# A change to a kernel

A Trainium2 kernel in Tile for eight cores. Each change is traced through the code before it is run; then its result is given, and at the end why.

## The inputs

From the reference program:

~~~python
D_MODEL = 2048
BATCH = 1
SEQ = 256
DEPTH = 1
DIFF_WIDTH = D_MODEL // 2
SB_WIDTH = D_MODEL - DIFF_WIDTH
DIFF_QK_DIM = 64
DIFF_V_DIM = 2 * DIFF_QK_DIM
DIFF_HEADS = DIFF_WIDTH // DIFF_V_DIM
SB_HEAD_DIM = 128
SB_HEADS = SB_WIDTH // SB_HEAD_DIM
D_FF = 4 * D_MODEL
ROPE_THETA = 500000.0
ROPE_FRACTION_DEN = 4
BLOCK_Q = 128
NORM_EPS = 1e-6
NEG_INF = -1e30
PROJ_SPLITS = (
    2 * DIFF_HEADS * DIFF_QK_DIM,
    2 * DIFF_HEADS * DIFF_QK_DIM,
    DIFF_HEADS * DIFF_V_DIM,
    SB_HEADS * SB_HEAD_DIM,
    SB_HEADS * SB_HEAD_DIM,
    SB_HEADS * SB_HEAD_DIM,
)
PROJ_WIDTH = sum(PROJ_SPLITS)
kernel_name = "hymba_diff_stickbreaking_hybrid"
_first_inputs = setup_float32
_narrow_inputs = setup_float32
~~~

The reference program's inputs, by name, type and shape, before any split over the cores:

~~~text
x: bfloat16 [1, 256, 2048]
ln1: bfloat16 [1, 2048]
w_in: bfloat16 [1, 2048, 6144]
lambda_q1: bfloat16 [1, 64]
lambda_k1: bfloat16 [1, 64]
lambda_q2: bfloat16 [1, 64]
lambda_k2: bfloat16 [1, 64]
diff_head_norm: bfloat16 [1, 128]
sb_head_norm: bfloat16 [1, 128]
w_out: bfloat16 [1, 2048, 2048]
ln2: bfloat16 [1, 2048]
w_mlp_in: bfloat16 [1, 2048, 8192]
w_mlp_out: bfloat16 [1, 8192, 2048]
ln_f: bfloat16 [2048]
~~~

## The kernel

This version passes the check below.

~~~python
import math
import numpy as np
import ml_dtypes
import concourse.bass as bass
from concourse import mybir
BF = mybir.dt.bfloat16
F32 = mybir.dt.float32
ACT = mybir.ActivationFunctionType
ALU = mybir.AluOpType
AX = mybir.AxisListType
NEG = -1e30
THETA = 500000.0
def input_shard_spec():
    every = ("core_a", "core_b", "hbm")
    return {
        "x": (None, None, every),
        "ln1": (None, every),
        "ln2": (None, every),
        "w_in": (None, None, every),
        "w_out": (None, None, every),
        "w_mlp_in": (None, None, every),
        "w_mlp_out": (None, every, None),
    }
def _tables():
    i = np.arange(128)
    cols = {}
    parts = []
    def put(name, a):
        start = sum(p.shape[1] for p in parts)
        parts.append(np.asarray(a, np.float32).reshape(128, -1))
        cols[name] = (start, start + parts[-1].shape[1])
    perm = np.zeros((128, 128))
    for u in (0, 64):
        for a in range(8):
            perm[u + a + 8, u + a] = 1
            perm[u + a, u + a + 8] = 1
    inv = THETA ** (-np.arange(0, 16, 2, dtype=np.float64) / 16)
    trig = {}
    for t in range(2):
        pos = np.arange(128) + 128 * t
        ang = pos[None, :] * inv[:, None]
        c = np.ones((128, 128))
        s = np.zeros((128, 128))
        for u in (0, 64):
            c[u : u + 8] = np.cos(ang)
            c[u + 8 : u + 16] = np.cos(ang)
            s[u : u + 8] = -np.sin(ang)
            s[u + 8 : u + 16] = np.sin(ang)
        trig[f"cos{t}"], trig[f"sin{t}"] = c, s
    for nm in ("cos0", "cos1", "sin0", "sin1"):
        put(nm, trig[nm])
    put("perm", perm)
    wide = np.zeros((128, 136))
    wide[i, (i % 16) * 8 + 7] = 1
    put("wide", wide)
    put("comb", (i[:, None] // 8 == i[None, :] // 8) * 1.0)
    for nm in ("ident", "mdiff", "msb", "later"):
        start = max(b for _, b in cols.values())
        cols[nm] = (start, start + 128)
    return np.concatenate(parts, 1).astype(ml_dtypes.bfloat16), cols
def _slot_table():
    rows = []
    for pid in range(8):
        rows.append([(8 * n + pid) // 6 for n in (1, 2, 4, 5, 0, 3)] + [((pid * 3 + i) % 4) * 2 for i in range(3)] + [0])
    return np.asarray(rows, np.int32)
def kernel(tc, ins, outs):
    nc = tc.nc
    out = outs[0][0]
    x, w_in, w_out = ins["x"][0], ins["w_in"][0], ins["w_out"][0]
    w1, w2 = ins["w_mlp_in"][0], ins["w_mlp_out"][0]
    table, cols = _tables()
    ncol = max(b for _, b in cols.values())
    cos_end, rot, ntab = cols["cos1"][1], cols["perm"][1], table.shape[1]
    slot_dram = nc.inline_tensor(_slot_table(), name="slot_table")
    rot_dram = nc.inline_tensor(np.concatenate([table[0:16, :rot], table[64:80, :rot]]), name="rotary_table")
    const_dram = nc.inline_tensor(np.ascontiguousarray(table[:, rot:]), name="const_table")
    E = mybir.EngineType
    with (
        tc.sbuf_pool(name="sb", bufs=1) as sb,
        tc.psum_pool(name="ps", bufs=4) as ps,
        tc.manual_schedule(),
    ):
        def T(name, shape, dt=BF):
            return sb.tile(shape, dt, name=name)
        def acc(name):
            return ps.tile([128, 512], F32, name=name, tag="acc")
        def att(name, dt=F32):
            return ps.tile([128, 512 if dt == F32 else 1024], dt, name=name, tag="att")
        const = T("const", [128, ncol])
        def C(name):
            a, b = cols[name]
            return const[:, a:b]
        ident = C("ident")
        xs = T("xs", [128, 2, 256])
        win = T("win", [128, 16, 768])
        wo = T("wo", [128, 16, 256])
        wm1 = T("wm1", [128, 16, 1024])
        wm2 = T("wm2", [128, 8, 2048])
        vecA = T("vecA", [2, 128])
        vecB = T("vecB", [8, 128])
        lnf = T("lnf", [128, 256])
        paced = []
        def load(dst, src, window=5):
            d = nc.sync.dma_start(out=dst, in_=src)
            if len(paced) >= window:
                tc.add_manual_dep(
                    d.ins,
                    paced[-window].ins.name,
                    mybir.DependencyInfo(mybir.DependencyClass.Sync, mybir.DependencyReason.DATA),
                    reason="bounded queue of weight loads",
                )
            paced.append(d)
        ones16 = T("ones16", [128, 128])
        nc.vector.memset(ones16[:], 1.0)
        nc.gpsimd.affine_select(
            out=ident, in_=ones16[:], pattern=[[-1, 128]], compare_op=ALU.is_equal, fill=0.0, base=0, channel_multiplier=1
        )
        nc.vector.memset(vecB[:], 0.0)
        nc.vector.memset(const[:, 0:cos_end], 1.0)
        nc.vector.memset(const[:, cos_end:rot], 0.0)
        korder = (*range(0, 16, 2), *range(1, 16, 2))
        win_v = w_in.rearrange("(k p) c -> p k c", p=128)
        nc.scalar.dma_start(out=win[:, korder[0]], in_=win_v[:, korder[0]])
        nc.scalar.preload_act_table_set("natural_log_exp_and_others")
        nc.sync.dma_start(out=xs[:], in_=x.rearrange("(t p) c -> p t c", p=128))
        nc.sync.dma_start(out=vecA[:], in_=ins["ln1"][0].rearrange("(c p) -> c p", p=128))
        for n, k in enumerate(korder):
            if n:
                load(win[:, k], win_v[:, k], 4 if n < 8 else 7)
            if n == 6:
                for i, nm in enumerate(("lambda_q1", "lambda_k1", "lambda_q2", "lambda_k2")):
                    nc.sync.dma_start(out=vecB[4 + i : 5 + i, 0:64], in_=ins[nm][:, :])
        def later_loads():
            for u in range(2):
                yield const[64 * u : 64 * u + 16, 0:rot], rot_dram[16 * u : 16 * u + 16, :]
            wo_v = w_out.rearrange("(k p) c -> p k c", p=128)
            for a in (8, 0):
                for k0, k1 in ((0, 3), (3, 6), (6, 8)):
                    yield wo[:, a + k0 : a + k1], wo_v[:, a + k0 : a + k1]
            w1_v = w1.rearrange("(k p) c -> p k c", p=128)
            for k in range(0, 16, 2):
                yield wm1[:, k, 0:768], w1_v[:, k, 0:768]
            for c, ks in ((0, (1, 3, 7, 11, 15)), (512, (1, 5, 9, 13))):
                for k in ks:
                    end = k + 1 if c == 0 and k in (1, 15) else k + 3
                    yield wm1[:, k:end:2, c : c + 512], w1_v[:, k:end:2, c : c + 512]
            for k in (0, 8):
                yield wm1[:, k : k + 7 : 2, 768:1024], w1_v[:, k : k + 7 : 2, 768:1024]
            yield const[:, rot:ntab], const_dram[:, :]
            w2_v = w2.rearrange("(k p) c -> p k c", p=128)
            for c0, c1 in ((0, 768), (768, 1536), (1536, 2048)):
                for k in range(8):
                    yield wm2[:, k, c0:c1], w2_v[:, k, c0:c1]
        rest = later_loads()
        gate = []
        def loads(n):
            for _ in range(n):
                nxt = next(rest, None)
                if nxt is None:
                    return
                load(*nxt, 8)
                if gate:
                    tc.add_manual_dep(
                        paced[-1].ins,
                        gate.pop().ins.name,
                        mybir.DependencyInfo(mybir.DependencyClass.Sync, mybir.DependencyReason.DATA),
                        reason="let the exchange into the DMA queues first",
                    )
        def hold(inst):
            gate[:] = [inst]
            return inst
        kc = T("kc", [128, 4], F32)
        nc.vector.memset(kc[:, 0:1], 1e-6)
        nc.vector.memset(kc[:, 1:2], 1.0)
        eps, one = kc[:, 0:1], kc[:, 1:2]
        ones32 = T("ones32", [128, 128], F32)
        nc.vector.memset(ones32[:], 1.0)
        warm_in = T("warm_in", [128, 256])
        nc.vector.memset(warm_in[:], 0.0)
        ident32 = T("ident32", [128, 128], F32)
        comb32 = T("comb32", [128, 128], F32)
        xsend = [T(f"xsend{t}", [128, 256 + 2 * t]) for t in range(2)]
        xr0 = [T(f"xr0{m}", [128, 8, 128]) for m in range(2)]
        xr1 = T("xr1", [128, 8, 258])
        ssq = T("ssq", [128, 2], F32)
        ssr = T("ssr", [128, 8, 2], F32)
        send = [T(f"send{t}", [128, 8, 128]) for t in range(2)]
        recv = [T(f"recv{t}", [128, 8, 128]) for t in range(2)]
        mixs = [[T(f"mixs{t}{h}", [128, 128]) for h in range(2)] for t in range(2)]
        mixr = [[T(f"mixr{t}{h}", [128, 8, 128]) for h in range(2)] for t in range(2)]
        xgs = [[T(f"xgs{t}{m}", [128, 128]) for m in range(2)] for t in range(2)]
        xgr = [[T(f"xgr{t}{m}", [128, 8, 128]) for m in range(2)] for t in range(2)]
        ress = [T(f"ress{t}", [128, 8, 2, 16]) for t in range(2)]
        resr = [T(f"resr{t}", [128, 8, 2, 16]) for t in range(2)]
        pieces = [
            [(0, 512), (512, 512), (1024, 512), (1536, 512)],
            [(0, 512), (512, 512), (1024, 512), (1536, 256), (1792, 256)],
        ]
        rssA, rsrA = T("rssA", [128, 2048]), T("rsrA", [128, 8, 256])
        rss = [T(f"rss{q}", [128, n]) for q, (_, n) in enumerate(pieces[1])]
        rsr = [T(f"rsr{q}", [128, n]) for q, (_, n) in enumerate(pieces[1])]
        ys = [T(f"ys{t}", [128, 256]) for t in range(2)]
        yr = [T(f"yr{t}", [128, 8, 256]) for t in range(2)]
        qz = [T(f"qz{t}", [128, 2, 128]) for t in range(2)]
        shared = [*xr0, xr1, ssr, *recv, *mixr[0], *mixr[1], *xgr[0], *xgr[1], *resr, rsrA, *rsr, *yr]
        with tc.collective(
            replica_groups=[list(range(8))], shared_outs=[s[:] for s in shared], sems=len(shared) + 4
        ) as cc:
            sem_of = {id(s): cc.sems[n] for n, s in enumerate(shared)}
            def exchange(dst, src, rows=slice(None), **pattern):
                sem = sem_of[id(dst)]
                if rows.start:
                    sem = cc.sems[len(shared) + (rows.start // 32 if dst is yr[1] else 0)]
                inc = cc.remote_dma_broadcast_einops(dst[rows], src[rows], remote_sem=sem, **pattern)
                cc.wait_inc(sem, inc, acquire=[dst[rows]])
            def rsqrt(dst, src, scale, bias):
                nc.scalar.activation(dst, src, ACT.Ln, bias=bias, scale=scale)
                nc.scalar.activation(dst, dst, ACT.Exp, scale=-0.5)
            g1 = T("g1", [128, 2], F32)
            junk = T("junk", [128, 256])
            sc = 128.0**-0.5
            r1c = [T(f"r1c{t}", [128, 2], F32) for t in range(2)]
            r1b = [T(f"r1b{t}", [128, 128], F32) for t in range(2)]
            fc = [T(f"fc{t}", [128, 256], F32) for t in range(2)]
            fs_ = [T(f"fs{t}", [128, 256], F32) for t in range(2)]
            def warm(n):
                p = acc("warm")
                for _ in range(n):
                    nc.tensor.matmul(p[:, 0:256], lhsT=ones16[:], rhs=warm_in[:], start=True, stop=True)
            def stage_x():
                ptr = [att(f"ptr{t}", BF) for t in range(2)]
                for t in range(2):
                    for m in range(2):
                        nc.tensor.transpose(
                            ptr[t][:, m * 128 : m * 128 + 128], xs[:, t, m * 128 : m * 128 + 128], ident
                        )
                    if t == 0:
                        p = att("pg1")
                        nc.tensor.matmul(p[:, 0:2], lhsT=vecA[:], rhs=C("ident")[0:2, 0:2], start=True, stop=True)
                        nc.vector.tensor_copy(g1[:], p[:, 0:2])
                for t in range(2):
                    p = ptr[t]
                    nc.vector.tensor_scalar(xsend[t][:, 0:128], p[:, 0:128], g1[:, 0:1], None, ALU.mult)
                    nc.scalar.activation(xsend[t][:, 128:256], p[:, 128:256], ACT.Copy, scale=g1[:, 1:2])
                    if t == 0:
                        for m in range(2):
                            exchange(xr0[m], xsend[0][:, m * 128 : m * 128 + 128], repeat="R p f -> S p R f")
                    nc.scalar.activation(junk[:], xs[:, t], ACT.Square, accum_out=ssq[:, t : t + 1])
                exchange(ssr, ssq, repeat="R p t -> S p R t")
                nc.vector.tensor_copy(ident32[:], ident)
            def stage_x1():
                hold(nc.gpsimd.tensor_copy(xsend[1][:, 256:258], win[:, korder[12], 0:2]))
                exchange_x1()
            def exchange_x1():
                inc = cc.remote_dma_broadcast_einops(
                    xr1[:, :, 0:256], xsend[1][:, 0:256], remote_sem=sem_of[id(xr1)], repeat="R p f -> S p R f"
                )
                cc.wait_inc(sem_of[id(xr1)], inc, acquire=[xr1[:]])
            def stage_r():
                ss = T("ss", [128, 2], F32)
                nc.vector.tensor_reduce(ss[:], ssr[:].rearrange("p r t -> p t r"), AX.X, ALU.add)
                rsqrt(ss[:], ss[:], 1.0 / 2048, eps)
                p = att("pr1")
                for t in range(2):
                    nc.vector.tensor_copy(r1c[t][:, 0:1], ss[:, t : t + 1])
                    nc.vector.tensor_scalar(r1c[t][:, 1:2], ss[:, t : t + 1], sc, None, ALU.mult)
                    dg = T(f"dg{t}", [128, 128], F32)
                    nc.vector.tensor_scalar(dg[:], ident32[:], ss[:, t : t + 1], None, ALU.mult)
                    yield
                    nc.tensor.matmul(
                        p[:, t * 128 : t * 128 + 128],
                        lhsT=ones32[:],
                        rhs=dg[:],
                        start=(t == 0),
                        stop=True,
                        skip_group_check=True,
                    )
                for t in range(2):
                    nc.scalar.activation(r1b[t][:], p[:, t * 128 : t * 128 + 128], ACT.Copy)
            def stage_fold(t):
                eng = (nc.vector, nc.gpsimd)[t]
                for dst, tab in ((fc[t], f"cos{t}"), (fs_[t], f"sin{t}")):
                    eng.tensor_tensor(dst[:, 128:256], C(tab), r1b[t][:], ALU.mult)
                    eng.tensor_scalar(dst[:, 0:128], dst[:, 128:256], 0.125, None, ALU.mult)
            def proj(t):
                pa, pb = acc(f"ppa{t}"), acc(f"ppb{t}")
                def mm(k, j):
                    dst = (pa if j < 2 else pb)[:, (j - 2 * (j > 1)) * 128 : (j - 2 * (j > 1)) * 128 + 128]
                    nc.tensor.matmul(
                        dst,
                        lhsT=win[:, k, j * 128 : j * 128 + 128],
                        rhs=xr1[:, k // 2, (k % 2) * 128 : (k % 2) * 128 + 128] if t else xr0[k % 2][:, k // 2, :],
                        start=(k == korder[0] and j in (0, 2)),
                        stop=(k == korder[15]),
                        skip_group_check=True,
                    )
                last = 12 if t else 15
                for k in korder[:last]:
                    for j in range(6):
                        mm(k, j)
                    yield
                def evac(i):
                    src = pb[:, (i - 1) * 256 : i * 256] if i else pa[:, 0:256]
                    eng = "act" if i else "dve"
                    dst = send[t][:, bass.ds(slots[eng][f"pair{i}"], 2), :]
                    src = src.rearrange("p (a n) -> p a n", a=2)
                    if i:
                        d = nc.scalar.activation(dst, src, ACT.Copy)
                    else:
                        d = nc.vector.tensor_copy(dst, src)
                    if i:
                        for o in evacs[:1]:
                            tc.declare_no_dep(d.ins, o.ins, reason="different slots of the send buffer")
                    evacs.append(d)
                    return d
                evacs = []
                for i in range(3):
                    for k in korder[last:]:
                        for j in (2 * i, 2 * i + 1):
                            mm(k, j)
                    if i:
                        evac(i - 1)
                    yield
                hold(evac(2))
                m = nc.gpsimd.memset(mark[:], 0.0)
                for o in evacs[:1]:
                    tc.add_manual_dep(
                        m.ins,
                        o.ins.name,
                        mybir.DependencyInfo(mybir.DependencyClass.Sync, mybir.DependencyReason.DATA),
                        reason="pairs of the send buffer",
                    )
                yield
                exchange(recv[t], send[t], rearrange="R p S f -> S p R f")
            mark = T("mark", [1, 2])
            slots = {}
            columns = (1, 2, 4, 5, 0, 3, "pair0", "pair1", "pair2")
            def registers(name, engine, c0, c1):
                pid = nc.engines[engine].partition_id()
                _, vals = nc.values_load_multi_w_load_instructions(
                    slot_dram[bass.ds(pid, 1), c0:c1],
                    engines=[engine],
                    min_val=0,
                    max_val=7 if c0 < 4 else 6,
                    skip_runtime_bounds_check_because="every entry of the constant table is in range",
                )
                slots[name] = dict(zip(columns[c0:c1], vals))
            def got(t, s, eng="pe"):
                return recv[t][:, bass.ds(slots[eng][s], 1), :].squeeze(1)
            gB = T("gB", [128, 8], F32)
            lm = T("lm", [128, 8], F32)
            cf = T("cf", [128, 4], F32)
            eps_d = cf[:, 3:4]
            def load_vectors():
                nc.gpsimd.dma_start(out=vecB[0:2, :], in_=ins["ln2"][0].rearrange("(c p) -> c p", p=128))
                nc.gpsimd.dma_start(out=vecB[2:3, :], in_=ins["diff_head_norm"][:, :])
                nc.gpsimd.dma_start(out=vecB[3:4, :], in_=ins["sb_head_norm"][:, :])
            def clear():
                for t in range(2):
                    nc.gpsimd.memset(send[t][:], 0.0)
                    nc.gpsimd.memset(qz[t][:], 0.0)
                zeros = warm_in[:, 0:128]
                for nm, src, step, op, fill in (
                    ("msb", zeros, 1, ALU.is_gt, NEG),
                    ("later", ones16[:], -1, ALU.is_gt, 0.0),
                    ("mdiff", zeros, -1, ALU.is_ge, NEG),
                ):
                    nc.gpsimd.affine_select(
                        out=C(nm),
                        in_=src,
                        pattern=[[step, 128]],
                        compare_op=op,
                        fill=fill,
                        base=0,
                        channel_multiplier=-step,
                    )
            def stage_gains():
                p = att("pgB")
                nc.tensor.matmul(p[:, 0:8], lhsT=vecB[:], rhs=C("ident")[0:8, 0:8], start=True, stop=True)
                nc.vector.tensor_copy(gB[:], p[:, 0:8])
                nc.vector.tensor_scalar(gB[:, 2:3], gB[:, 2:3], 0.8, None, ALU.mult)
                nc.vector.tensor_tensor(lm[:, 0:1], gB[:, 4:5], gB[:, 5:6], ALU.mult)
                nc.vector.tensor_tensor(lm[:, 1:2], gB[:, 6:7], gB[:, 7:8], ALU.mult)
                yield
                p = att("plm")
                nc.tensor.matmul(p[:, 0:2], lhsT=ones32[:], rhs=lm[:, 0:2], start=True, stop=True)
                nc.scalar.activation(lm[:, 2:4], p[:, 0:2], ACT.Exp)
                nc.vector.scalar_tensor_tensor(lm[:, 4:5], lm[:, 3:4], -0.2, lm[:, 2:3], ALU.add, ALU.subtract)
                nc.vector.tensor_scalar(lm[:, 6:7], lm[:, 4:5], -1.0, 1.0, ALU.mult, ALU.max)
                nc.vector.tensor_tensor(lm[:, 6:7], lm[:, 6:7], lm[:, 4:5], ALU.max)
                nc.vector.reciprocal(cf[:, 0:1], lm[:, 6:7])
                nc.vector.tensor_tensor(cf[:, 1:2], lm[:, 4:5], cf[:, 0:1], ALU.mult)
                nc.scalar.activation(lm[:, 7:8], lm[:, 6:7], ACT.Ln)
                nc.vector.tensor_scalar(cf[:, 2:3], lm[:, 7:8], -2.0, math.log(3.4e38 / 128), ALU.mult, ALU.add)
                nc.vector.tensor_scalar(cf[:, 3:4], cf[:, 0:1], cf[:, 0:1], 1e-6, ALU.mult, ALU.mult)
                nc.vector.tensor_scalar(cf[:, 3:4], cf[:, 3:4], 1e-18, None, ALU.max)
            V = [T(f"V{t}", [128, 2, 128]) for t in range(2)]
            kr = [T(f"kr{t}", [128, 128]) for t in range(2)]
            def attention(t):
                nk = t + 1
                n128 = 128 * nk
                po = [None, None]
                def square(h):
                    sq = T(f"sq{t}{h}", [128, 128])
                    nc.scalar.activation(sq[:], po[h], ACT.Square)
                    return sq
                o2 = [T(f"o2{t}{h}", [128, 128], F32) for h in range(2)]
                def gained(h, gain):
                    nc.vector.tensor_scalar(o2[h][:], po[h], gain, None, ALU.mult)
                def head_norm(h, sq, gain):
                    pn = att(f"pn{t}{h}")
                    nc.tensor.matmul(pn[:, 0:128], lhsT=ones16[:], rhs=sq[:], start=True, stop=True)
                    rr = T(f"rr{t}{h}", [128, 128], F32)
                    ll = T(f"ll{t}{h}", [128, 128], F32)
                    if h:
                        gained(h, gain)
                    nc.scalar.activation(ll[:], pn[:, 0:128], ACT.Ln, bias=eps_d if h == 0 else eps, scale=1.0 / 128)
                    if h:
                        yield
                    nc.scalar.activation(rr[:], ll[:], ACT.Exp, scale=-0.5)
                    if h == 0:
                        yield
                        nc.vector.scalar_tensor_tensor(
                            o2[h][:], ll[:], cf[:, 2:3], o2[h][:], ALU.is_lt, ALU.mult
                        )
                    hold(nc.vector.tensor_tensor(mixs[t][h][:], o2[h][:], rr[:], ALU.mult))
                    exchange(mixr[t][h], mixs[t][h], repeat="R p f -> S p R f")
                qs = T(f"qs{t}", [128, 128])
                nc.vector.tensor_tensor(qs[:], got(t, 3, "dve"), r1b[t][:], ALU.mult)
                pr = att(f"prope{t}")
                for n in (1, 0):
                    nc.tensor.matmul(
                        pr[:, n * 128 : n * 128 + 128],
                        lhsT=C("perm"),
                        rhs=got(t, n),
                        start=(n == 1),
                        stop=True,
                        skip_group_check=True,
                    )
                t1 = sb.tile([128, 256], F32, name=f"t1{t}", tag="t1")
                t2 = sb.tile([128, 256], F32, name=f"t2{t}", tag="t2")
                nc.gpsimd.tensor_tensor(t2[:, 128:256], got(t, 1, "pool"), fc[t][:, 128:256], ALU.mult)
                nc.vector.tensor_tensor(t2[:, 0:128], got(t, 0, "dve"), fc[t][:, 0:128], ALU.mult)
                for sl in (slice(0, 128), slice(128, 256)):
                    nc.vector.tensor_tensor(t1[:, sl], pr[:, sl], fs_[t][:, sl], ALU.mult)
                for u, eng in ((1, nc.gpsimd), (0, nc.vector)):
                    sl = slice(64 * u, 64 * u + 64)
                    eng.tensor_tensor(qz[t][sl, u, :], t1[sl, 0:128], t2[sl, 0:128], ALU.add)
                nc.vector.tensor_tensor(kr[t][:], t1[:, 128:256], t2[:, 128:256], ALU.add)
                pz = att(f"pz{t}")
                for kt in range(nk):
                    dst = pz[:, kt * 128 : kt * 128 + 128]
                    if kt == t:
                        nc.tensor.matmul(
                            dst, lhsT=ident, rhs=C("msb"), start=(kt == 0), stop=False, skip_group_check=True
                        )
                    nc.tensor.matmul(
                        dst, lhsT=got(kt, 4), rhs=qs[:], start=(kt == 0 and t == 1), stop=True, skip_group_check=True
                    )
                pv = att(f"pv{t}", BF)
                for n, s in enumerate((2, 5)):
                    nc.tensor.transpose(pv[:, n * 128 : n * 128 + 128], got(t, s), ident)
                za = sb.tile([128, 256], F32, name=f"za{t}", tag="za")[:, 0:n128]
                ze = sb.tile([128, 256], F32, name=f"ze{t}", tag="ze")[:, 0:n128]
                zl = sb.tile([128, 256], F32, name=f"zl{t}", tag="zl")[:, 0:n128]
                zp = sb.tile([128, 256], F32, name=f"zp{t}", tag="zp")[:, 0:n128]
                zn = sb.tile([128, 256], F32, name=f"zn{t}", tag="zn")[:, 0:n128]
                kts = [slice(kt * 128, kt * 128 + 128) for kt in range(nk)]
                for kt in range(nk):
                    nc.scalar.activation(za[:, kts[kt]], pz[:, kts[kt]], ACT.Abs, scale=r1c[kt][:, 1:2])
                nc.scalar.activation(ze, za, ACT.Exp, scale=-1.0)
                for kt in range(nk):
                    nc.scalar.activation(zp[:, kts[kt]], pz[:, kts[kt]], ACT.Relu, scale=r1c[kt][:, 1:2])
                nc.scalar.activation(zl, ze, ACT.Ln, bias=one)
                nc.scalar.activation(
                    V[t][:].rearrange("p a b -> p (a b)"), pv[:, 0:256], ACT.Copy, scale=r1c[t][:, 0:1]
                )
                nc.gpsimd.tensor_tensor(zn, zp, za, ALU.subtract)
                nc.gpsimd.tensor_tensor(zn, zn, zl, ALU.subtract)
                yield
                pd = att(f"pd{t}")
                for u in range(2):
                    nc.tensor.matmul(
                        pd[:, u * n128 + t * 128 : u * n128 + t * 128 + 128],
                        lhsT=ident,
                        rhs=C("mdiff"),
                        start=(u == 0),
                        stop=False,
                        skip_group_check=True,
                    )
                for u in range(2):
                    for kt in range(nk):
                        nc.tensor.matmul(
                            pd[:, u * n128 + kt * 128 : u * n128 + kt * 128 + 128],
                            lhsT=qz[t][:, u, :],
                            rhs=kr[kt][:],
                            start=False,
                            stop=True,
                            skip_group_check=True,
                        )
                sm = T(f"sm{t}", [128, 8], F32)
                nc.vector.tensor_reduce(
                    sm[:, 0:2],
                    pd[:, 0 : 2 * n128].rearrange("p (u k) -> p u k", u=2),
                    AX.X,
                    ALU.max,
                    negate=True,
                )
                e = T(f"e{t}", [128, 2, n128], F32)
                sp = T(f"sp{t}", [128, n128])
                nc.vector.tensor_tensor(sp[:], zp, zl, ALU.add)
                for u in (1, 0):
                    nc.scalar.activation(
                        e[:, u, :],
                        pd[:, u * n128 : u * n128 + n128],
                        ACT.Exp,
                        bias=sm[:, u : u + 1],
                        accum_out=sm[:, 2 + u : 3 + u],
                    )
                yield
                pss = att(f"pss{t}")
                nc.tensor.matmul(
                    pss[:, 0:n128], lhsT=C("later"), rhs=sp[:], start=True, stop=(t == 0), skip_group_check=True
                )
                if t == 1:
                    nc.tensor.matmul(
                        pss[:, 0:128], lhsT=ones16[:], rhs=sp[:, 128:256], start=False, stop=True, skip_group_check=True
                    )
                nc.vector.reciprocal(sm[:, 5:6], sm[:, 3:4])
                nc.vector.tensor_tensor(zn, zn, pss[:, 0:n128], ALU.subtract)
                at = T(f"at{t}", [128, n128])
                nc.scalar.activation(at[:], zn, ACT.Exp)
                nc.vector.tensor_tensor(sm[:, 7:8], sm[:, 5:6], cf[:, 1:2], ALU.mult)
                nc.vector.reciprocal(sm[:, 4:5], sm[:, 2:3])
                nc.vector.tensor_scalar(e[:, 1, :], e[:, 1, :], sm[:, 7:8], None, ALU.mult)
                nc.vector.tensor_tensor(sm[:, 6:7], sm[:, 4:5], cf[:, 0:1], ALU.mult)
                w = T(f"w{t}", [128, n128])
                nc.vector.scalar_tensor_tensor(w[:], e[:, 0, :], sm[:, 6:7], e[:, 1, :], ALU.mult, ALU.add)
                yield
                p1_ = att(f"po{t}1")
                po[1] = p1_[:, 0:128]
                for kt in range(nk):
                    nc.tensor.matmul(
                        po[1],
                        lhsT=V[kt][:, 1, :],
                        rhs=at[:, kt * 128 : kt * 128 + 128],
                        start=(kt == 0),
                        stop=(kt == nk - 1),
                    )
                sq1 = square(1)
                yield
                pw = att(f"pw{t}", BF)
                wT = T(f"wT{t}", [128, n128])
                for kt in range(nk):
                    nc.tensor.transpose(pw[:, kt * 128 : kt * 128 + 128], w[:, kt * 128 : kt * 128 + 128], ident)
                nc.vector.tensor_copy(wT[:], pw[:, 0:n128])
                norm1 = head_norm(1, sq1, gB[:, 3:4])
                next(norm1)
                yield
                p0_ = att(f"po{t}0")
                po[0] = p0_[:, 0:128]
                for kt in range(nk):
                    nc.tensor.matmul(
                        po[0],
                        lhsT=V[kt][:, 0, :],
                        rhs=wT[:, kt * 128 : kt * 128 + 128],
                        start=(kt == 0),
                        stop=(kt == nk - 1),
                    )
                sq0 = square(0)
                gained(0, gB[:, 2:3])
                yield from norm1
                yield
                yield from head_norm(0, sq0, gB[:, 2:3])
                yield
            def stage_o(t):
                px = [acc(f"px{t}{m}") for m in range(2)]
                def head(h, m, r0=0, r1=8):
                    for r in range(r0, r1):
                        nc.tensor.matmul(
                            px[m][:, 0:128],
                            lhsT=wo[:, h * 8 + r, m * 128 : m * 128 + 128],
                            rhs=mixr[t][h][:, r, :],
                            start=False,
                            stop=(h == 0 and r == 7),
                        )
                for m in range(2):
                    nc.tensor.matmul(
                        px[m][:, 0:128], lhsT=xs[:, t, m * 128 : m * 128 + 128], rhs=ident, start=True, stop=False
                    )
                head(1, 0)
                head(1, 1, 0, 4)
                yield
                for m in range(2):
                    if m:
                        head(1, 1, 4, 8)
                    head(0, m)
                    if m == 0:
                        hold(nc.vector.tensor_scalar(xgs[t][0][:], px[m][:, 0:128], gB[:, 0:1], None, ALU.mult))
                    else:
                        hold(nc.scalar.activation(xgs[t][1][:], px[m][:, 0:128], ACT.Copy, scale=gB[:, 1:2]))
                    exchange(xgr[t][m], xgs[t][m], repeat="R p f -> S p R f")
                    yield
                for m in range(2):
                    nc.vector.tensor_copy(ress[t][:, :, m, :], px[m][:, 0:128].rearrange("p (s t) -> p s t", s=8))
                exchange(resr[t], ress[t], rearrange="R p S m t -> S p R m t")
            uT = [T(f"uT{t}", [128, 8, 128]) for t in range(2)]
            def m1(t):
                p = [acc(f"pm1{t}{f4}") for f4 in range(2)]
                def part(ff0, m):
                    for ff in (ff0, ff0 + 1):
                        if ff > ff0:
                            yield
                        for r in range(8):
                            nc.tensor.matmul(
                                p[ff // 4][:, (ff % 4) * 128 : (ff % 4) * 128 + 128],
                                lhsT=wm1[:, 2 * r + m, ff * 128 : ff * 128 + 128],
                                rhs=xgr[t][m][:, r, :],
                                start=(m == 0 and ff % 4 == 0 and r == 0),
                                stop=(m == 1 and r == 7),
                                skip_group_check=True,
                            )
                def done(f4):
                    ru = sb.tile([128, 512], F32, name=f"ru{t}{f4}", tag="ru")
                    nc.scalar.activation(ru[:], p[f4][:], ACT.Relu)
                    nc.vector.tensor_tensor(
                        uT[t][:, f4 * 4 : f4 * 4 + 4, :].rearrange("p a b -> p (a b)"), ru[:], ru[:], ALU.mult
                    )
                for ff0, m in ((0, 0), (2, 0), (4, 0), (0, 1), (2, 1), (4, 1), (6, 0), (6, 1)):
                    yield from part(ff0, m)
                    yield
                    if (ff0, m) == (2, 1):
                        done(0)
                        yield
                done(1)
                yield
            def m2(t):
                for q, (c0, n) in enumerate(pieces[t]):
                    p = acc(f"pm2{t}{q}")
                    for ff in range(8):
                        nc.tensor.matmul(
                            p[:, 0:n],
                            lhsT=uT[t][:, ff, :],
                            rhs=wm2[:, ff, c0 : c0 + n],
                            start=(ff == 0),
                            stop=(ff == 7),
                        )
                        if ff in (1, 3, 5):
                            yield
                    if t == 0:
                        nc.scalar.activation(rssA[:, c0 : c0 + n], p[:, 0:n], ACT.Copy)
                        if q == 3:
                            exchange(rsrA, rssA, rearrange="R (S t) (b f) -> S (t b) R f", sizes={"b": 8, "t": 16})
                    else:
                        nc.scalar.activation(rss[q][:], p[:, 0:n], ACT.Copy)
                        exchange(rsr[q], rss[q], rearrange="R (S t) f -> S (R t) f")
                    yield
            x1f = [T(f"x1f{t}", [128, 256], F32) for t in range(2)]
            xhl = T("xhl", [128, 2, 256])
            fst = T("fst", [128, 16], F32)
            def stage_res(t):
                xc = sb.tile([128, 2, 16, 8], BF, name=f"xc{t}", tag="xc")
                for m in range(2):
                    nc.gpsimd.tensor_copy(xc[:, m], resr[t][:, :, m, :].rearrange("p b t -> p t b"))
                yield
                p = att(f"px1{t}")
                for m in range(2):
                    nc.tensor.matmul(
                        p[:, m * 128 : m * 128 + 128],
                        lhsT=xc[:, m].rearrange("p t b -> p (t b)"),
                        rhs=ident,
                        start=(m == 0),
                        stop=True,
                        skip_group_check=True,
                    )
                nc.vector.tensor_copy(x1f[t][:], p[:, 0:256])
                s = fst[:, 8 * t : 8 * t + 1]
                nc.scalar.activation(junk[:, 0:256], x1f[t][:], ACT.Square, accum_out=s)
                yield
                p = att(f"pv1{t}")
                nc.tensor.matmul(p[:, 0:1], lhsT=comb32[:], rhs=s, start=True, stop=True)
                v = fst[:, 8 * t + 1 : 8 * t + 2]
                nc.vector.tensor_scalar(v, p[:, 0:1], 1.0 / 2048, 1e-6, ALU.mult, ALU.add)
                if t == 1:
                    nc.vector.tensor_scalar(xhl[:, 0], x1f[t][:], v, None, ALU.mult)
                    nc.vector.scalar_tensor_tensor(xhl[:, 1], x1f[t][:], v, xhl[:, 0], ALU.mult, ALU.subtract)
                nc.vector.reciprocal(v, v)
            out_v = out.rearrange("(h r t) (b f) -> h (t b) r f", h=2, r=8, b=8)
            def stage_f(t):
                v = fst[:, 8 * t + 1 : 8 * t + 2]
                s = fst[:, 8 * t + 2 : 8 * t + 3]
                yl = sb.tile([128, 256], F32, name=f"yl{t}", tag="yl")
                if t == 0:
                    xf = x1f[0]
                    nc.vector.tensor_reduce(yl[:], rsrA[:].rearrange("p r f -> p f r"), AX.X, ALU.add)
                    yield
                    nc.vector.scalar_tensor_tensor(xf[:], yl[:], v, xf[:], ALU.mult, ALU.add)
                    nc.scalar.activation(junk[:, 0:256], xf[:], ACT.Square, accum_out=s)
                    nc.vector.tensor_tensor(yl[:], xf[:], lnf[:], ALU.mult)
                else:
                    p = att(f"pf{t}")
                    a = cols["wide"][0]
                    for i in range(2):
                        nc.tensor.matmul(p[:, 0:256], lhsT=ident, rhs=xhl[:, i], start=(i == 0), stop=False)
                    for q, (c0, n) in enumerate(pieces[t]):
                        for c in range(0, n, 256):
                            b = (c0 + c) // 256
                            nc.tensor.matmul(
                                p[:, 0:256],
                                lhsT=const[:, a + 7 - b : a + 135 - b],
                                rhs=rsr[q][:, c : c + 256],
                                start=False,
                                stop=(b == 7),
                            )
                    nc.scalar.activation(junk[:, 0:256], p[:, 0:256], ACT.Square, scale=v, accum_out=s)
                    nc.vector.scalar_tensor_tensor(yl[:], p[:, 0:256], v, lnf[:], ALU.mult, ALU.mult)
                yield
                p2 = att(f"pf2{t}")
                nc.tensor.matmul(p2[:, 0:1], lhsT=comb32[:], rhs=s, start=True, stop=True)
                rf = fst[:, 8 * t + 3 : 8 * t + 4]
                rsqrt(rf, p2[:, 0:1], 1.0 / 2048, eps)
                nc.vector.tensor_scalar(ys[t][:], yl[:], rf, None, ALU.mult)
                rows = 32 if t else 64
                for i in range(128 // rows):
                    part = slice(rows * i, rows * i + rows)
                    exchange(yr[t], ys[t], part, repeat="R p f -> S p R f")
                    (nc.scalar if t and i % 2 else nc.sync).dma_start(out=out_v[t, part], in_=yr[t][part])
                    yield
            def run(g, n=10**6):
                for _ in range(n):
                    if next(g, StopIteration) is StopIteration:
                        return
            registers("pe", E.PE, 0, 5)
            warm(1)
            registers("dve", E.DVE, 4, 7)
            load_vectors()
            stage_x()
            warm(11)
            registers("act", E.Activation, 7, 9)
            registers("pool", E.Pool, 0, 1)
            clear()
            p0, p1 = proj(0), proj(1)
            run(p0, 5)
            rs = stage_r()
            run(rs, 1)
            run(p0, 1)
            run(rs)
            gains = stage_gains()
            run(gains, 1)
            run(p0, 3)
            run(gains)
            run(p0, 2)
            stage_x1()
            loads(4)
            run(p0)
            loads(11)
            stage_fold(0)
            a0, a1 = attention(0), attention(1)
            o0, o1 = stage_o(0), stage_o(1)
            m1a, m1b, m2a, m2b = m1(0), m1(1), m2(0), m2(1)
            res0, res1 = stage_res(0), stage_res(1)
            run(p1, 5)
            run(a0, 1)
            stage_fold(1)
            for n in (1, 2, 2, 1):
                run(p1, n)
                run(a0, 1)
            run(a0, 1)
            run(p1, 1)
            run(a0)
            loads(1)
            run(p1)
            loads(1)
            run(o0, 3)
            loads(8)
            run(a1, 1)
            run(m1a, 1)
            run(a1, 1)
            run(m1a, 2)
            run(a1, 1)
            run(m1a, 2)
            run(a1, 1)
            run(o0)
            run(m1a, 1)
            run(a1, 1)
            run(m1a, 1)
            run(a1, 1)
            loads(2)
            run(m1a, 1)
            run(a1, 1)
            run(m1a, 1)
            run(a1)
            loads(2)
            run(m1a, 3)
            run(o1, 1)
            run(m1a, 1)
            run(o1, 2)
            loads(100)
            run(m1a)
            run(o1)
            nc.gpsimd.tensor_copy(comb32[:], C("comb"))
            nc.gpsimd.dma_start(
                out=lnf[:],
                in_=ins["ln_f"].rearrange("(b f) -> b f", b=8).unsqueeze(0).to_broadcast([16, 8, 256]),
            )
            run(m1b, 6)
            for _ in range(3):
                run(res0, 1)
                run(m1b, 3)
            run(m1b)
            for _ in range(3):
                run(m2a, 3)
                run(res1, 1)
            run(m2a)
            f0, f1 = stage_f(0), stage_f(1)
            for _ in range(3):
                run(m2b, 4)
                run(f0, 1)
            run(m2b)
            run(f0)
            run(f1)
~~~

## The check

Each version is built for the chip and then run in the instruction-level simulator with its race detector on. The run must end, and the outputs must be finite and agree with the reference within bounds. A version can fail by a data race, a semaphore race, a deadlock, NaN or inf, wrong values, a read of memory that it has not written, or a refusal by the build. The simulator fills memory that was never written with NaN and refuses most reads of bytes that still belong to an earlier tile. Tile gives a tile its slot at its first write; tiles of one tag take their slots in the order in which the code first writes them, while other ready work may be reordered; a deadlock over slots is found when the kernel is built.

## Change 1, to the kernel above

~~~diff
--- before.py
+++ after.py
@@ -720,9 +720,9 @@
                 rf = fst[:, 8 * t + 3 : 8 * t + 4]
                 rsqrt(rf, p2[:, 0:1], 1.0 / 2048, eps)
                 nc.vector.tensor_scalar(ys[t][:], yl[:], rf, None, ALU.mult)
-                rows = 32 if t else 64
-                for i in range(128 // rows):
-                    part = slice(rows * i, rows * i + rows)
+                ends = (0, 16, 48, 88, 128) if t else (0, 64, 128)
+                for i in range(len(ends) - 1):
+                    part = slice(ends[i], ends[i + 1])
                     exchange(yr[t], ys[t], part, repeat="R p f -> S p R f")
                     (nc.scalar if t and i % 2 else nc.sync).dma_start(out=out_v[t, part], in_=yr[t][part])
                     yield
~~~

### Trace

1. The diff has one hunk, in the tail of `stage_f`.
 - `rows = 32 if t else 64` becomes `ends`, a tuple of edges.
 - For t=0 the parts stay 0:64 and 64:128. For t=1 they become 0:16, 16:48, 48:88 and 88:128.
 - The buffers touched are `ys[t]`, `yr[t]` and `out_v[t]`. The semaphore index inside `exchange` is touched through `rows.start`.
 - No pool tag, PSUM bank or tile size changes.

2. Coverage. The t=1 parts have 16, 32, 40 and 40 rows, 128 in all, with no gap or overlap. `len(ends) - 1` gives 4 trips for t=1 and 2 for t=0, so `run(f0)` and `run(f1)` meet the same number of yields. Each output DMA reads `yr[t][part]`, the rows its own exchange acquired. `ys[1]` is written whole by the `tensor_scalar` before the loop. Coverage closes.

3. Legality of starts 16, 48 and 88. These rows are used only by `exchange` and `dma_start`; no compute engine takes an operand at those starts. For DMA the Trainium skill says the engine count follows the slowest dimension's divisors, so 40 rows spread over fewer engines than 16 rows. That is a matter of speed. How the remote broadcast shapes its increment for 40 rows is not printed; `inc` is returned and passed to `wait_inc`, so no constant here contradicts it.

4. Semaphores. The index lines are `sem = sem_of[id(dst)]` and, when `rows.start` is nonzero, `sem = cc.sems[len(shared) + (rows.start // 32 if dst is yr[1] else 0)]`. Let L be `len(shared)`; the pool has L+4 entries.
 - Before, t=0: start 0 used the semaphore of `yr[0]`, and start 64 used L+0.
 - Before, t=1: start 0 used the semaphore of `yr[1]`; starts 32, 64 and 96 used L+1, L+2 and L+3. All were distinct.
 - After, t=0: unchanged, with start 64 on L+0.
 - After, t=1: start 0 uses the semaphore of `yr[1]`; start 16 gives 16//32 = 0, so L+0; start 48 gives L+1; start 88 gives L+2. L+3 is unused.
 No index is out of bounds, but L+0 now serves both `yr[0][64:128]` and `yr[1][16:48]`.

5. Is the sharing harmless because one exchange is over before the other starts? On a single core, `run(f0)` issues the second half of `yr[0]` and its `wait_inc` before `run(f1)`. The increments, however, come from all eight cores, so the order between cores must be followed.

6. Take cores A, B and C. A waits on L+0 for `yr[0][64:128]` from every sender. In the driver, f0's third trip sends 0:64, then `run(m2b)` finishes, then `run(f0)` sends 64:128. So B's last `rsr` exchange is traced before B's second `yr[0]` send.
 C's `stage_f(1)` needs `rsr[q]` from B, the local `xhl`, `lnf` and `fst`. None of these reads `yr[0]`. Thus C's `ys[1]` does not depend on B's `yr[0][64:128]` having landed at A. C's send of `yr[1][16:48]` can raise A's L+0 while B's increment for `yr[0][64:128]` is outstanding.

7. Could C's own wait on `yr[0]` hold its later send back? Even if it did, that wait shows data landed at C, not at A. B's broadcast reaches different destinations, and the Trainium skill says nothing orders DMAs across the engines. It also warns that two DMAs in flight sharing one semaphore let the later one's early completions fill the earlier one's count, and advises one semaphore per in-flight slot. No printed barrier lies between f0 and f1. The suspicion therefore stands.

8. Consequence. A's wait on L+0 can be met by a mixture of increments from `yr[0]` and `yr[1]`. The `out_v[0, 64:128]` store could then read `yr[0]` rows not yet delivered. The ambiguity of the wait itself is what a race detector meets first; the stale read follows only on unlucky schedules. A hang is not indicated: the increments and waits still total the same amounts if counts accumulate.

9. Remaining places. The queue choice `nc.scalar if t and i % 2` still puts trips 1 and 3 on the scalar queue, writing disjoint rows of `out`. That closes.

10. Weighing. Shapes, coverage and bounds hold. The one fault is that start 16 divides to 0 and collides with the semaphore of the second half of `yr[0]`, with no ordering across cores. The forecast is a semaphore race; stale data in `yr[0]` ranks behind it as a possible effect.

Verdict before the run: it fails with a semaphore race (chance of passing: 5 in 100).

### Result

The version failed with a semaphore race.

~~~text
concourse.bass_interp.WorkerRaceCondition: Worker process crashed during simulation: 1 (exit code 1), 2 (exit code 1)
Worker 1 raised bass_rust.SemaphoreRace: core 0 (I-1338) increments semaphore 125:collective_24_88 from 16 to 18 and is ordered neither after SP (I-2458)'s wait for it >= 16 nor after core 0 (I-1313) (incremented it to 2), core 7 (I-1313) (incremented it to 4), core 4 (I-1313) (incremented it to 6), core 6 (I-1313) (incremented it to 8), core 2 (I-1313) (incremented it to 10), core 3 (I-1313) (incremented it to 12), core 1 (I-1313) (incremented it to 14), core 5 (I-1313) (incremented it to 16), which that wait counted: on hardware it may land first and be what that wait saw instead.
(The other workers' errors are in this exception's `raised`, and on stderr.)
~~~

## Trying a fix

Steps 4 and 6 found it: starts 64 of yr[0] and 16 of yr[1] share L+0. Semaphore 125 likely is that entry: the eight I-1313 increments reach the 16 that SP's I-2458 awaits, and core 0's I-1338 adds 18, unordered. Each part needs its own semaphore.

~~~diff
--- before.py
+++ after.py
@@ -211,5 +211,5 @@
                 sem = sem_of[id(dst)]
                 if rows.start:
-                    sem = cc.sems[len(shared) + (rows.start // 32 if dst is yr[1] else 0)]
+                    sem = cc.sems[len(shared) + (1 + rows.start // 32 if dst is yr[1] else 0)]
                 inc = cc.remote_dma_broadcast_einops(dst[rows], src[rows], remote_sem=sem, **pattern)
                 cc.wait_inc(sem, inc, acquire=[dst[rows]])
~~~

Starts 16, 48 and 88 of yr[1] now give L+1, L+2 and L+3, while start 64 of yr[0] keeps L+0 and the zero starts keep their buffers' own semaphores. The largest index is the last of the L+4 entries, so the pool still suffices. Each wait then counts one exchange only. The remaining risk is a hidden fault in the parts of 16 or 40 rows, such as an unfamiliar partition range; it weighs little, since the failing version was built and reached the exchanges. Chance of passing: 92 in 100.

The patched version passed the check.

The pass confirms that separate slots remove the reported race; the patched version was not run on a chip. The patch cures the fault and keeps every part of the change, with no wait added. That 125 is entry L+0 was guessed; `shared` has 24 entries, so L is 24, and the name "collective_24_88" agrees with that. "core 0's I-1338 adds 18" is false: it adds 2, "from 16 to 18".

## Why change 1 failed

The message gives the rule: an increment ordered neither after the wait nor after those it counted may be what the wait saw. The earlier starts 32, 64 and 96 floored to 1, 2 and 3, so slot 0 stayed with `yr[0]`.

On a chip the run could be harmed (not run): the message says the increment "may land first", and the DMA page of the Trainium skill reports stale data from shared semaphores. The store could then read rows of `yr[0]` that have not arrived.

The trace in hindsight. The forecast was right, and by the real cause. Step 4 decided it, with "16//32 = 0, so L+0"; steps 6 and 7 showed why nothing orders the senders.

Step 3 rested partly on lines left out, the broadcast's increment for 40 rows; the patched version keeps those parts, which settles it for the simulator. The result also settles step 5's doubt about overlap across cores. Step 8's possible effect, a stale read of `yr[0]`, follows from the shared slot, which the patched version does not have.

To carry over. When a change moves the edges of a split transfer, recompute every semaphore index derived from the start row, and compare the results with the slots of other buffers as well as with each other. Where two transfers do share a slot and a wait counts only the earlier one's increments, the later increments must be ordered after that wait or after the increments which that wait counted.
